# A change to a kernel

A Trainium2 kernel in Tile. Each change is traced through the code before it is run; then its result is given, and at the end why.

## The inputs

From the reference program:

~~~python
D_MODEL = 1024
BATCH = 1
SEQ = 1024
DEPTH = 2
N_MIXERS = 2
PLE_DIM = 256
CONV_DIM = D_MODEL
CONV_WIDTH = 31
HEAD_DIM = 64
HEADS_PER_GROUP = 8
DILATION_GROUPS = ((128, 1), (512, 4), (2048, 16))
N_GROUPS = len(DILATION_GROUPS)
QKV_DIM = N_GROUPS * HEADS_PER_GROUP * HEAD_DIM
ATTN_OUT_DIM = HEADS_PER_GROUP * HEAD_DIM
BLOCK = 128
ROPE_THETA = 500000.0
ROT_DIM = HEAD_DIM // 4
EPS = 1e-6
NEG_INF = -1e30
N_CONV_LAYERS = (DEPTH + 1) // 2
N_ATTN_LAYERS = DEPTH // 2
OUT_SCALE = (2.0 * DEPTH) ** -0.5
PLE_SCALE = 0.5
DEPTH_2 = 1
GRID_W = 64
NA_HEADS = 8
NA_HEAD_DIM = 64
NA_WIDTH = NA_HEADS * NA_HEAD_DIM
NA_ROWS = 8
NA_COLS = 16
RET_HEADS = 4
RET_QK_DIM = 64
RET_V_DIM = 2 * RET_QK_DIM
RET_QK_WIDTH = RET_HEADS * RET_QK_DIM
RET_V_WIDTH = RET_HEADS * RET_V_DIM
RET_CHUNK = 128
ROPE_BASE = 10000.0
MIX_WIDTH = NA_WIDTH + RET_V_WIDTH
IN_WIDTH = 3 * NA_WIDTH + 2 * RET_QK_WIDTH + 2 * RET_V_WIDTH
D_FF = 4 * D_MODEL
NEG = -1e30
F32 = jnp.float32
def setup_inputs(seed=0):
    out = dict(first_inputs(seed))
    for name, value in second_inputs(seed + 1).items():
        if name != "x":
            out[name + "_2"] = value
    return out
def setup_inputs(seed=0):
    import zlib
    import numpy as np
    out = dict(_drawn_inputs(seed))
    spreads = {}
    factors = {'norm_g': 8.0,
     'conv_dw_b': 6.37,
     'conv_ln_g': 8.0,
     'conv_ln_b': 8.0,
     'attn_q_norm': 8.0,
     'attn_k_norm': 8.0,
     'ple_norm_g': 64.0,
     'na_rpb_2': 200.0,
     'ret_norm_gain_2': 51.17,
     'norm_mix_2': 10.303,
     'norm_mlp_2': 51.744,
     'norm_final_2': 19.182}
    for name, (base, spread) in spreads.items():
        noise = np.random.default_rng([zlib.crc32(name.encode()), seed]).standard_normal(out[name].shape)
        drawn = base * np.exp(spread * noise) if base else spread * noise
        out[name] = __import__('jax').numpy.asarray(drawn.astype(out[name].dtype))
    for name, factor in factors.items():
        out[name] = (out[name] * factor).astype(out[name].dtype)
    return out
~~~

## The kernel

This version passes the check below. Parts that the changes do not touch are left out, as marked.

~~~python
import math
from contextlib import ExitStack
import numpy as np
import concourse.bass as bass
import concourse.tile as tile
from concourse import mybir
from concourse.masks import make_identity
F32 = mybir.dt.float32
FR = mybir.dt.float32r
BF = mybir.dt.bfloat16
I32 = mybir.dt.int32
AF = mybir.ActivationFunctionType
ALU = mybir.AluOpType
AX = mybir.AxisListType
PSUM = bass.MemoryType.PSUM
P = 128
S = 1024
D = 1024
KT = D // P
NT = S // P
EPS = 1e-6
NEG = -1e30
TAPS = 31
PAD = TAPS - 1
POOL_TAPS = 11
W_SIZE = 1024
W_PAIRS = 5
V_LG, V_LB, V_DB, N_VEC = range(4)
G_N0, G_P0, G_N1, G_P1, G_MIX, G_MLP, G_FIN = range(7)
class Kern:
    def __init__(self, tc, A):
        self.tc, self.nc, self.A = tc, tc.nc, A
        self.uid = 0
        self.dma_rr = 0
    def nm(self, s):
        self.uid += 1
        return f"{s}_{self.uid}"
    def pool(self, ctx, name, side=None, space=None, bufs=1):
        kw = dict(name=name, bufs=bufs, reuse_waits="tile")
        if side is not None:
            kw["side"] = side
        if space is not None:
            kw["space"] = space
        return ctx.enter_context(self.tc.tile_pool(**kw))
    def t(self, pool, shape, dt, tag, bufs=1):
        return pool.tile(shape, dt, tag=tag, name=self.nm(tag), bufs=bufs)
    def split(self, hi, lo, src, hi_eng="act", lo_eng="dve"):
        nc = self.nc
        if hi_eng == "act":
            nc.scalar.activation(hi, src, AF.Copy)
        elif hi_eng == "dve":
            nc.vector.tensor_copy(hi, src)
        else:
            nc.gpsimd.tensor_copy(hi, src)
        eng = nc.vector if lo_eng == "dve" else nc.gpsimd
        eng.tensor_tensor(out=lo, in0=src, in1=hi.bitcast(F32), op=ALU.subtract)
    def mm(self, *shape):
        return self.t(self.psm, list(shape) or [P, 512], F32, "mm", 2)
    def tr(self, *shape):
        return self.t(self.psm, list(shape) or [P, 4, P], F32, "tr", 2)
    def split_ps(self, hi, lo, src, scale=1.0):
        self.nc.scalar.activation(hi, src, AF.Copy, scale=scale)
        if scale == 1.0:
            self.nc.vector.tensor_tensor(out=lo, in0=src, in1=hi.bitcast(F32), op=ALU.subtract)
        else:
            self.nc.vector.scalar_tensor_tensor(out=lo, in0=src, scalar=scale, in1=hi.bitcast(F32),
                                                op0=ALU.mult, op1=ALU.subtract)
    def wpieces(self, src, kt, n, hi_eng="act", lo_eng="dve"):
        nc = self.nc
        per = W_SIZE // n
        got = []
        for k0 in range(0, kt, per):
            kk = min(per, kt - k0)
            st = self.t(self.wpool, [P, W_SIZE], F32, "ws", 2)
            nc.sync.dma_start(st[:, : kk * n], src[:, k0 * n : (k0 + kk) * n])
            pool, bufs = self.wpool, W_PAIRS
            if self.w_turn >= W_PAIRS:
                pool, bufs = self.wmore, self.n_more
            self.w_turn = (self.w_turn + 1) % (W_PAIRS + self.n_more)
            hi = self.t(pool, [P, W_SIZE], FR, "wh", bufs)
            lo = self.t(pool, [P, W_SIZE], FR, "wl", bufs)
            self.split(hi[:, : kk * n], lo[:, : kk * n], st[:, : kk * n], hi_eng, lo_eng)
            for k in range(kk):
                got.append((hi[:, k * n : (k + 1) * n], lo[:, k * n : (k + 1) * n]))
        return got
    def mm3(self, out, stat, mov, first, last):
        nc = self.nc
        (sh, sl), (mh, ml) = stat, mov
        nc.tensor.matmul(out, sh, mh, start=first, stop=False)
        nc.tensor.matmul(out, sh, ml, start=False, stop=False)
        nc.tensor.matmul(out, sl, mh, start=False, stop=last)
    def more_weights(self, ctx, n):
        self.n_more, self.w_turn = n, 0
        self.wmore = self.pool(ctx, self.nm("wmore"), side="left") if n else None
    def rstd(self, pool, ssq, n, width, tag="rstd"):
        nc = self.nc
        r = self.t(pool, [P, n], F32, tag, 4)
        nc.gpsimd.tensor_scalar(out=r, in0=ssq, scalar1=1.0 / width, scalar2=EPS, op0=ALU.mult, op1=ALU.add)
        nc.gpsimd.tensor_tensor(out=r, in0=r, in1=self.mhalf[:, :n], op=ALU.pow)
        return r
    def gain(self, pool, n, bufs=2):
        g = self.t(pool, [P, D], F32, "gain", bufs)
        self.nc.scalar.dma_start(g, self.A["gains"][n : n + 1, :].to_broadcast([P, D]))
        return g
    def normed(self, pool, x, gain, junk=None, bufs=2):
        nc = self.nc
        junk = self.t(*(junk or (pool, [P, D], BF, "junk", 1)))
        ssq = self.t(pool, [P, 1], F32, "ssq", 4)
        nc.scalar.activation(junk, x, AF.Square, accum_out=ssq)
        r = self.rstd(pool, ssq, 1, D, "rx")
        h = self.t(pool, [P, D], F32, "h", bufs)
        nc.vector.scalar_tensor_tensor(out=h, in0=x, scalar=r, in1=gain, op0=ALU.mult, op1=ALU.mult)
        return h
    def turn(self, h, hi, lo):
        nc = self.nc
        kt = h.shape[1] // P
        for k0 in range(0, kt, 4):
            kk = min(4, kt - k0)
            pt = self.tr()
            for k in range(kk):
                nc.tensor.transpose(pt[:, k, :], h[:, (k0 + k) * P : (k0 + k + 1) * P], self.ident)
            self.split_ps(hi(k0, kk), lo(k0, kk), pt[:, :kk, :])
    def full_dst(self, T, i):
        def g(k, kk):
            return T[:, k, i * P : (i + 1) * P] if kk == 1 else T[:, k : k + kk, i * P : (i + 1) * P]
        return g
    def tile_dst(self, T):
        def g(k, kk):
            return T[:, k, :] if kk == 1 else T[:, k : k + kk, :]
        return g
    def newH(self):
        return (self.t(self.hpool, [P, KT, S], FR, "Hh"), self.t(self.hpool, [P, KT, S], FR, "Hl"))
    def norm_into(self, pool, x, H, i, gain, junk=None):
        h = self.normed(pool, x, gain, junk)
        self.turn(h, self.full_dst(H[0], i), self.full_dst(H[1], i))
    def setup(self, ctx):
        nc, A = self.nc, self.A
# ... lines 138 to 145 left out
        self.psm = self.pool(ctx, "psm", space=PSUM)
        self.mhalf = self.t(c, [P, 16], F32, "mhalf")
        nc.gpsimd.memset(self.mhalf, -0.5)
def ple_proj(K, l, pp, pl):
    nc, A = K.nc, K.A
    w = [K.wpieces(A["ple_w_proj"][l, n], 2, 512) for n in range(2)]
    for i in range(NT):
        pi = K.t(pl, [P, 256], F32, "p", 2)
        nc.sync.dma_start(pi, A["p"][l, i * P : (i + 1) * P, :])
        ph = K.t(pl, [P, 2, P], FR, "ph", 2)
        pq = K.t(pl, [P, 2, P], FR, "pq", 2)
        K.turn(pi, K.tile_dst(ph), K.tile_dst(pq))
        for n in range(2):
            out = K.mm()
            for k in range(2):
                K.mm3(out, (ph[:, k, :], pq[:, k, :]), w[n][k], k == 0, k == 1)
            o = K.t(pl, [P, 512], F32, "sig", 3)
            nc.scalar.activation(o, out, AF.Copy)
            nc.sync.dma_start(pp[l][i * P : (i + 1) * P, n * 512 : (n + 1) * 512], o)
def layer0_segment(K, x_in, x1, x2, pp, zt, sg):
    with ExitStack() as ctx:
        K.more_weights(ctx, 3)
        pl = K.pool(ctx, "l0", side="right")
        ps = K.pool(ctx, "ps0", space=PSUM)
        conv_part(K, x_in, zt, sg, pp, pl, ps)
        return conv_out_part(K, x_in, zt, sg, pp, x1, x2, pl, ps)
def conv_part(K, x_in, zt, sg, pp, pl, ps):
    nc, A = K.nc, K.A
    H = K.newH()
    gn = K.gain(pl, G_N0)
    for i in range(NT):
        xi = K.t(pl, [P, D], F32, "x", 3)
        (nc.sync if i % 2 else nc.scalar).dma_start(xi, x_in[i * P : (i + 1) * P, :])
        K.norm_into(pl, xi, H, i, gn)
    dw = K.t(pl, [P, 8 * TAPS], F32, "dw")
    nc.scalar.dma_start(dw, A["dw"])
    def chan_gemm(w, n):
        out = K.mm()
        for k in range(KT):
            c = slice(n * 512, (n + 1) * 512)
            K.mm3(out, w[k], (H[0][:, k, c], H[1][:, k, c]), k == 0, k == KT - 1)
        return out
    ys = {}
    def ab(m):
        wb = K.wpieces(A["conv_w_in"][8 + m], KT, P)
        wa = K.wpieces(A["conv_w_in"][m], KT, P)
        y = K.t(pl, [P, PAD + S], F32, "y", 4)
        ys[m] = y
        nc.gpsimd.memset(y[:, :PAD], 0.0)
        for n in range(2):
            pb = chan_gemm(wb, n)
            sb = K.t(pl, [P, 512], F32, "sig", 3)
            nc.scalar.activation(sb, pb, AF.Sigmoid)
            pa = chan_gemm(wa, n)
            nc.vector.tensor_tensor(out=y[:, PAD + n * 512 : PAD + (n + 1) * 512], in0=pa, in1=sb, op=ALU.mult)
    def conv(m):
        y = ys.pop(m)
        acc = K.t(ps, [P, S], F32, "acc", 2)
        zp = K.t(pl, [P, S], F32, "pp", 2)
        nv = TAPS - POOL_TAPS
        for j in range(nv, TAPS):
            wj = dw[:, m * TAPS + j : m * TAPS + j + 1]
            if j == nv:
                nc.scalar.activation(zp, y[:, j : j + S], AF.Copy, scale=wj)
            else:
                tmp = K.t(pl, [P, S], F32, "x", 3)
                nc.scalar.activation(tmp, y[:, j : j + S], AF.Copy, scale=wj)
                nc.gpsimd.tensor_tensor(out=zp, in0=zp, in1=tmp, op=ALU.add)
        for j in range(nv):
            wj = dw[:, m * TAPS + j : m * TAPS + j + 1]
            if j == 0:
                nc.vector.tensor_scalar(out=acc, in0=y[:, j : j + S], scalar1=wj,
                                        scalar2=K.vec[:, V_DB * 8 + m : V_DB * 8 + m + 1],
                                        op0=ALU.mult, op1=ALU.add)
            else:
                nc.vector.scalar_tensor_tensor(out=acc, in0=y[:, j : j + S], scalar=wj, in1=acc,
                                               op0=ALU.mult, op1=ALU.add)
        nc.vector.tensor_tensor(out=zp, in0=acc, in1=zp, op=ALU.add)
        nc.sync.dma_start(zt[m], zp)
    def gate(m):
        w = K.wpieces(A["conv_w_in"][16 + m], KT, P)
        for n in range(2):
            pg = chan_gemm(w, n)
            g = K.t(pl, [P, 512], F32, "sig", 3)
            nc.scalar.activation(g, pg, AF.Silu)
            nc.sync.dma_start(sg[m][:, n * 512 : (n + 1) * 512], g)
    todo = [(ab, m) for m in range(8)] + [(gate, m) for m in range(8)] + [(lambda l: ple_proj(K, l, pp, pl), 0)]
    lead = {0: 3, 1: 4, 2: 5, 3: 7, 4: 9, 5: 11, 6: 13, 7: 16}
    n = 0
# ... lines 235 to 238 left out
        conv(m)
    for f, a in todo[n:]:
        f(a)
class TokPhase:
    def __init__(self, K, w_src, kt, prep, done, pl, tags=("ah", "al")):
        self.K, self.w_src, self.kt, self.prep_f, self.done = K, w_src, kt, prep, done
        self.pl, self.tags = pl, tags
        self.act, self.w = {}, None
    def load(self):
        if self.w is None:
            self.w = [self.K.wpieces(self.w_src[n], self.kt, 512) for n in range(2)]
    def prep(self, i):
        K = self.K
        hi, lo = [K.t(self.pl, [P, self.kt, P], FR, t, 2 if self.tags[0] != self.tags[1] else 4) for t in self.tags]
        self.act[i] = (hi, lo, self.prep_f(i, hi, lo))
    def gemm(self, i):
        K = self.K
        self.load()
        hi, lo, more = self.act.pop(i)
        outs = []
        for n in range(2):
            out = K.mm()
            for k in range(self.kt):
                K.mm3(out, (hi[:, k, :], lo[:, k, :]), self.w[n][k], k == 0, k == self.kt - 1)
            outs.append(out)
        self.done(i, outs, more)
def run_tok(phases, ahead=2, fill=None):
    seq = [(p, i) for p in phases for i in range(NT)]
    for n in range(min(ahead, len(seq))):
        seq[n][0].prep(seq[n][1])
    if fill is not None:
        fill()
    for n, (p, i) in enumerate(seq):
        p.load()
        if n + ahead < len(seq):
            q, j = seq[n + ahead]
            q.prep(j)
        p.gemm(i)
def ple_phase(K, l, x1, x2, pp, gcol, pl, sh=None, **kw):
    nc, A = K.nc, K.A
    gp, gn = K.gain(pl, G_P0 if l == 0 else G_P1), K.gain(pl, gcol)
    junk = (sh, [P, D], BF, "h", 2) if sh else None
    def prep(i, hi, lo):
        xi = K.t(pl, [P, D], F32, "x", 3)
        nc.sync.dma_start(xi, x1[i * P : (i + 1) * P, :])
        ppi = K.t(sh, [P, D], F32, "x", 2) if sh else K.t(pl, [P, D], F32, "pp", 2)
        nc.sync.dma_start(ppi, pp[l][i * P : (i + 1) * P, :])
        h = K.normed(pl, xi, gp, junk)
        K.turn(h, K.tile_dst(hi), K.tile_dst(lo))
        return xi, ppi
    def done(i, outs, more):
        xi, ppi = more
        for n, out in enumerate(outs):
            c = slice(n * 512, (n + 1) * 512)
            s = K.t(sh or pl, [P, 512], F32, "sig", 3)
            nc.scalar.activation(s, out, AF.Sigmoid)
            nc.gpsimd.tensor_tensor(out=s, in0=s, in1=ppi[:, c], op=ALU.mult)
            nc.vector.tensor_tensor(out=xi[:, c], in0=xi[:, c], in1=s, op=ALU.add)
        nc.sync.dma_start(x2[i * P : (i + 1) * P, :], xi)
        if i == 0:
            ph.H = K.newH()
        K.norm_into(pl, xi, ph.H, i, gn, junk)
    ph = TokPhase(K, A["ple_w_gate"][l], KT, prep, done, pl, **kw)
    return ph
def residual(K, i, outs, x_old, x_new, pl, bufs=3):
    nc = K.nc
    xi = K.t(pl, [P, D], F32, "x", bufs)
    nc.sync.dma_start(xi, x_old[i * P : (i + 1) * P, :])
    for n, out in enumerate(outs):
        c = slice(n * 512, (n + 1) * 512)
        nc.vector.tensor_tensor(out=xi[:, c], in0=out, in1=xi[:, c], op=ALU.add)
    if x_new is not None:
        nc.sync.dma_start(x_new[i * P : (i + 1) * P, :], xi)
    return xi
def conv_out_part(K, x_in, zt, sg, pp, x1, x2, pl, ps):
    nc, A = K.nc, K.A
    def prep(i, hi, lo):
        z = K.t(pl, [P, KT, P], F32, "h", 2)
        g = K.t(pl, [P, KT, P], F32, "pp", 2)
        c = slice(i * P, (i + 1) * P)
        nc.sync.dma_start(z, zt.rearrange("m p t -> p m t")[:, :, c])
        nc.sync.dma_start(g, sg.rearrange("m p t -> p m t")[:, :, c])
        pt = K.t(ps, [P, KT, P], F32, "acc", 2)
        for m in range(KT):
            nc.tensor.transpose(pt[:, m, :], z[:, m, :], K.ident)
        st = K.t(pl, [P, 2, 6], F32, "st", 2)
        for n in range(2):
            nc.vector.bn_stats(st[:, n, :], pt[:, 4 * n : 4 * n + 4, :].rearrange("p a b -> p (a b)"))
        mv = K.t(pl, [P, 2], F32, "mv", 2)
        nc.vector.bn_aggr(mv, st.rearrange("p a b -> p (a b)"))
        r = K.rstd(pl, mv[:, 1:2], 1, 1.0, "rln")
        zn = K.t(pl, [P, KT, P], F32, "h", 2)
        nc.vector.tensor_scalar(out=zn, in0=pt, scalar1=mv[:, 0:1], scalar2=r,
                                op0=ALU.subtract, op1=ALU.mult)
        t = K.t(pl, [P, KT, P], F32, "x", 3)
        for k0 in range(0, KT, 4):
            pb = K.tr()
            for k in range(4):
                nc.tensor.transpose(pb[:, k, :], zn[:, k0 + k, :], K.ident)
            for k in range(4):
                m = k0 + k
                nc.scalar.activation(t[:, m, :], pb[:, k, :], AF.Silu,
                                     scale=K.vec[:, V_LG * 8 + m : V_LG * 8 + m + 1],
                                     bias=K.vec[:, V_LB * 8 + m : V_LB * 8 + m + 1])
        nc.vector.tensor_tensor(out=t, in0=t, in1=g, op=ALU.mult)
        K.split(hi, lo, t)
    def done(i, outs, more):
        residual(K, i, outs, x_in, x1, pl)
    def fill():
        ple_proj(K, 1, pp, pl)
    a = TokPhase(K, A["conv_w_out"], KT, prep, done, pl, tags=("y", "y"))
    b = ple_phase(K, 0, x1, x2, pp, G_N1, pl, tags=("y", "y"))
    run_tok([a, b], fill=fill)
    return b.H
DIL = (1, 4, 16)
ROT = 16
INV_FREQ = [float(v) for v in (np.float32(1.0) / np.power(np.float32(500000.0), np.arange(0, 16, 2, dtype=np.float32) / np.float32(16)))]
TWO_PI = 2.0 * math.pi
RND = 12582912.0
def two_pi_parts():
    a = np.float32(6.28125)
    b = np.float32(np.frombuffer((np.array([TWO_PI - float(a)], np.float32).view(np.uint32) & np.uint32(0xFFFFF000)).tobytes(), np.float32)[0])
    c = np.float32(TWO_PI - float(a) - float(b))
    return float(a), float(b), float(c)
def rope_tables(K, pl, sh):
# ... lines 364 to 368 left out
    nc.vector.tensor_copy(pf, pi)
    ang = K.t(sh, [P, 8, 24], F32, "sig", 3)
    for f in range(8):
        nc.vector.tensor_scalar(out=ang[:, f, :], in0=pf, scalar1=INV_FREQ[f], scalar2=None, op0=ALU.mult)
    trig = []
    pa, pb, pc = two_pi_parts()
    for which in range(2):
        shift = 0.25 if which == 0 else 0.0
        q = K.t(sh, [P, 8, 24], F32, "h", 2)
        r = K.t(pl, [P, 8, 24], F32, "trig", 2)
        nc.vector.tensor_scalar(out=q, in0=ang, scalar1=1.0 / TWO_PI, scalar2=shift, op0=ALU.mult, op1=ALU.add)
        nc.vector.tensor_scalar(out=q, in0=q, scalar1=RND, scalar2=None, op0=ALU.add)
        nc.vector.tensor_scalar(out=q, in0=q, scalar1=-RND, scalar2=None, op0=ALU.add)
        nc.vector.scalar_tensor_tensor(out=r, in0=q, scalar=-pa, in1=ang, op0=ALU.mult, op1=ALU.add)
        nc.vector.scalar_tensor_tensor(out=r, in0=q, scalar=-pb, in1=r, op0=ALU.mult, op1=ALU.add)
        nc.vector.scalar_tensor_tensor(out=r, in0=q, scalar=-pc, in1=r, op0=ALU.mult, op1=ALU.add)
        if which == 0:
            nc.vector.tensor_scalar(out=r, in0=r, scalar1=math.pi / 2, scalar2=None, op0=ALU.add)
        nc.vector.tensor_scalar(out=r, in0=r, scalar1=3.1415925, scalar2=-3.1415925, op0=ALU.min, op1=ALU.max)
        nc.scalar.activation(r, r, AF.Sin)
        trig.append(r)
    cos, sin = trig
    gn = K.t(pl, [P, 2, 64], F32, "qkg")
    nc.sync.dma_start(gn, A["qk_gain"])
    TC = K.t(pl, [P, 24, 2, 16], F32, "TC")
    TS = K.t(pl, [P, 24, 2, 16], F32, "TS")
    bc = lambda ap: ap.unsqueeze(1).to_broadcast([P, 24, 8])
    for w in range(2):
        c3 = cos.rearrange("p f n -> p n f")
        s3 = sin.rearrange("p f n -> p n f")
        nc.vector.tensor_tensor(out=TC[:, :, w, 0:8], in0=c3, in1=bc(gn[:, w, 0:8]), op=ALU.mult)
        nc.vector.tensor_tensor(out=TC[:, :, w, 8:16], in0=c3, in1=bc(gn[:, w, 8:16]), op=ALU.mult)
        nc.vector.tensor_tensor(out=TS[:, :, w, 8:16], in0=s3, in1=bc(gn[:, w, 0:8]), op=ALU.mult)
        nc.vector.scalar_tensor_tensor(out=TS[:, :, w, 0:8], in0=s3, scalar=-1.0, in1=bc(gn[:, w, 8:16]),
                                       op0=ALU.mult, op1=ALU.mult)
    return gn, TC, TS
def attn_segment(K, H, y_dram, sh):
    nc, tc, A = K.nc, K.tc, K.A
    passes = [(0, 0), (2, 0), (1, 0), (1, 1), (2, 1), (0, 1)]
    last = {0: 1, 1: 0}
    gdram = {p: tc.dram_tile([S, 264], F32, name=f"go{p[0]}{p[1]}") for p in passes if last[p[1]] != p[0]}
    with ExitStack() as ctx:
        K.more_weights(ctx, 3)
        pl = K.pool(ctx, "attn", side="right")
        ps = K.pool(ctx, "ps2", space=PSUM)
        mask01 = K.t(pl, [P, 384], F32, "mask01")
        nc.sync.dma_start(mask01, A["mask01"])
        mask2 = K.t(pl, [P, P], F32, "mask2")
        nc.sync.dma_start(mask2, A["mask2"])
        masks = [mask01, mask01, mask2]
        gn, TC, TS = rope_tables(K, pl, sh)
        KRh = K.t(pl, [P, 2, 4, P], FR, "KRh")
        KRl = K.t(pl, [P, 2, 4, P], FR, "KRl")
        def tokens(g, s):
            if g == 2:
                return slice(s, S, 8)
            if g == 1:
                return slice(s // 2 + 512 * (s % 2), 512 * (s % 2 + 1), 4)
            return slice(s * P, (s + 1) * P)
        def stat(g, s):
            return lambda k: (H[0][:, k, tokens(g, s)], H[1][:, k, tokens(g, s)])
        def stage_a(c, g, hh, s, w):
            st = stat(g, s)
            slot = c["n"] % 4
            qk = K.mm()
            for k in range(KT):
                K.mm3(qk, st(k), w[0][k], k == 0, k == KT - 1)
            vv = K.mm(P, 4, 64)
            for k in range(KT):
                K.mm3(vv, st(k), w[1][k], k == 0, k == KT - 1)
            sq = K.t(sh, [P, 512], F32, "sig", 3)
            nc.scalar.activation(sq, qk, AF.Square)
            ssq = K.t(pl, [P, 8], F32, "ssq8", 3)
            nc.vector.tensor_reduce(out=ssq, in_=sq.rearrange("p (h d) -> p h d", h=8), op=ALU.add, axis=AX.X)
            r = K.rstd(pl, ssq, 8, 64, "r8")
            qn = K.t(sh, [P, 2, 4, 64], F32, "h", 2)
            nc.vector.tensor_tensor(out=qn.rearrange("p g h d -> p (g h) d"), in0=qk.rearrange("p (h d) -> p h d", h=8),
                                    in1=r.unsqueeze(2).to_broadcast([P, 8, 64]), op=ALU.mult)
            V = K.t(pl, [P, 4, P], FR, "V", 4)
            nc.scalar.activation(V[:, :, 0:64], vv, AF.Copy)
            nc.vector.tensor_tensor(out=V[:, :, 64:128], in0=vv, in1=V[:, :, 0:64].bitcast(F32), op=ALU.subtract)
            i = g * 8 + s
            tb = lambda T, a, b: T[:, i, :, a:b].unsqueeze(2).to_broadcast([P, 2, 4, b - a])
            t2 = K.t(pl, [P, 2, 4, 16], F32, "rot", 2)
            nc.gpsimd.tensor_tensor(out=t2[:, :, :, 0:8], in0=qn[:, :, :, 8:16], in1=tb(TS, 0, 8), op=ALU.mult)
            nc.gpsimd.tensor_tensor(out=t2[:, :, :, 8:16], in0=qn[:, :, :, 0:8], in1=tb(TS, 8, 16), op=ALU.mult)
            nc.gpsimd.tensor_tensor(out=qn[:, :, :, 0:16], in0=qn[:, :, :, 0:16], in1=tb(TC, 0, 16), op=ALU.mult)
            nc.gpsimd.tensor_tensor(out=qn[:, :, :, 0:16], in0=qn[:, :, :, 0:16], in1=t2, op=ALU.add)
            nc.gpsimd.tensor_tensor(out=qn[:, :, :, 16:64], in0=qn[:, :, :, 16:64],
                                    in1=gn[:, :, 16:64].unsqueeze(2).to_broadcast([P, 2, 4, 48]), op=ALU.mult)
            pt = K.tr()
            qf = qn.rearrange("p g h d -> p (g h d)")
            for j in range(4):
                nc.tensor.transpose(pt[:, j, :], qf[:, j * P : (j + 1) * P], K.ident)
            Qh = K.t(pl, [P, 2, P], FR, "Qh", 2)
            Ql = K.t(pl, [P, 2, P], FR, "Ql", 2)
            K.split_ps(Qh, Ql, pt[:, 0:2, :])
            K.split_ps(KRh[:, :, slot, :], KRl[:, :, slot, :], pt[:, 2:4, :])
            return dict(Q=(Qh, Ql), V=V, slot=slot)
        def stage_b(c, g, hh, s, cur, prev):
            slot = cur["slot"]
            if prev is None:
                nb, vs = 1, [cur["V"]]
                mk = masks[g][:, 128:256] if g < 2 else masks[g]
                kk = lambda T, a, pr: T[64 * a : 64 * a + 64, pr, slot, :]
            elif slot > 0:
                nb, vs = 2, [prev["V"], cur["V"]]
                mk = masks[g][:, 0:256]
                kk = lambda T, a, pr: T[64 * a : 64 * a + 64, pr, slot - 1 : slot + 1, :]
            else:
                nb, vs = 2, [cur["V"], prev["V"]]
                mk = masks[g][:, 128:384]
                kk = lambda T, a, pr: T[64 * a : 64 * a + 64, pr, 0:4:3, :]
            nk = nb * P
            if g == last[hh]:
                G = K.t(sh, [P, D], F32, "x", 2)[:, : 3 * 264].rearrange("p (n d) -> p n d", n=3)
                for n, o in enumerate(o for o in range(3) if o != g):
                    nc.sync.dma_start(G[:, 1 + n, :], gdram[o, hh][tokens(g, s), :])
                go = G[:, 0, :]
            else:
                go = K.t(pl, [P, 264], F32, "G", 2)
            o_ps = K.t(ps, [P, 4, P], F32, "o", 1)
            for pr in range(2):
                pe = K.t(pl, [P, 2, 256], F32, "pe", 3)
                sps = [K.t(ps, [P, 256], F32, "s", 2) for _ in range(2)]
                for a in range(2):
                    qh, ql = cur["Q"][0][64 * a : 64 * a + 64, pr, :], cur["Q"][1][64 * a : 64 * a + 64, pr, :]
                    K.mm3(sps[a][:, :nk], (qh, ql), (kk(KRh, a, pr), kk(KRl, a, pr)), True, True)
                for a in range(2):
                    h = 2 * pr + a
                    nc.vector.tensor_tensor_reduce(out=pe[:, a, :nk], in0=sps[a][:, :nk], in1=mk, scale=-0.125, scalar=3e38,
                                                   op0=ALU.add, op1=ALU.min, accum_out=go[:, 256 + h : 257 + h])
                    nc.scalar.activation(pe[:, a, :nk], pe[:, a, :nk], AF.Exp, scale=-1.0,
                                         bias=go[:, 256 + h : 257 + h], accum_out=go[:, 260 + h : 261 + h])
                pt = K.t(ps, [P, 2, 2, P], F32, "pt", 1)
                for a in range(2):
                    for b in range(nb):
                        nc.tensor.transpose(pt[:, a, b, :], pe[:, a, b * P : (b + 1) * P], K.ident)
                Th = K.t(sh, [P, 2, 2, P], FR, "ah", 2)
                Tl = K.t(sh, [P, 2, 2, P], FR, "al", 2)
                K.split_ps(Th[:, :, :nb, :], Tl[:, :, :nb, :], pt[:, :, :nb, :])
                for a in range(2):
                    h = 2 * pr + a
                    for b in range(nb):
                        nc.tensor.matmul(o_ps[:, h, :], Th[:, a, b, :], vs[b][:, h, :], start=b == 0, stop=False)
                        nc.tensor.matmul(o_ps[:, h, 0:64], Tl[:, a, b, :], vs[b][:, h, 0:64], start=False, stop=b == nb - 1)
            tmp = K.t(pl, [P, 4, 64], F32, "otmp", 2)
            nc.scalar.activation(tmp, o_ps[:, :, 64:128], AF.Copy)
            nc.vector.tensor_tensor(out=go[:, 0:256].rearrange("p (h d) -> p h d", h=4), in0=o_ps[:, :, 0:64], in1=tmp, op=ALU.add)
            if g == last[hh]:
                combine(g, hh, s, G)
            else:
                nc.sync.dma_start(gdram[g, hh][tokens(g, s), :], go)
        def combine(g, hh, s, G):
            nm = G[:, :, 256:260]
            mn = K.t(pl, [P, 4], F32, "cmn", 2)
            nc.vector.tensor_reduce(out=mn, in_=nm.rearrange("p g h -> p h g"), op=ALU.min, axis=AX.X)
            e = K.t(pl, [P, 3, 4], F32, "ce", 2)
            nc.vector.tensor_tensor(out=e, in0=mn.unsqueeze(1).to_broadcast([P, 3, 4]), in1=nm, op=ALU.subtract)
            nc.scalar.activation(e, e, AF.Exp)
            d = K.t(pl, [P, 3, 4], F32, "cd", 2)
            nc.vector.tensor_tensor(out=d, in0=e, in1=G[:, :, 260:264], op=ALU.mult)
            z = K.t(pl, [P, 4], F32, "cz", 2)
            nc.vector.tensor_reduce(out=z, in_=d.rearrange("p g h -> p h g"), op=ALU.add, axis=AX.X)
            nc.vector.reciprocal(z, z)
            nc.vector.tensor_tensor(out=e, in0=e, in1=z.unsqueeze(1).to_broadcast([P, 3, 4]), op=ALU.mult)
            for n in range(3):
                v = G[:, n, 0:256].rearrange("p (h d) -> p h d", h=4)
                nc.gpsimd.tensor_tensor(out=v, in0=v, in1=e[:, n, :].unsqueeze(2).to_broadcast([P, 4, 64]), op=ALU.mult)
            y = K.t(pl, [P, 256], F32, "y", 2)
            nc.vector.tensor_tensor(out=y, in0=G[:, 0, 0:256], in1=G[:, 1, 0:256], op=ALU.add)
            nc.vector.tensor_tensor(out=y, in0=y, in1=G[:, 2, 0:256], op=ALU.add)
            nc.sync.dma_start(y_dram[tokens(g, s), hh * 256 : (hh + 1) * 256], y)
        c = {"n": 0}
        steps = [(g, hh, s) for g, hh in passes for s in range(NT)]
        ws = {}
        def weights(g, hh):
            if (g, hh) not in ws:
                ws.clear()
                a = A["attn_w_qkv"][g * 2 + hh]
                ws[(g, hh)] = K.wpieces(a[:, : KT * 512], KT, 512), K.wpieces(a[:, KT * 512 :], KT, 256)
            return ws[(g, hh)]
        def run_a(n):
            g, hh, s = steps[n]
            r = stage_a(c, g, hh, s, weights(g, hh))
            c["n"] += 1
            return r
        done = {0: run_a(0)}
        for n, (g, hh, s) in enumerate(steps):
            if n + 1 < len(steps):
                done[n + 1] = run_a(n + 1)
            has_prev = (g == 0 and s > 0) or (g == 1 and s % 2 == 1)
            stage_b(c, g, hh, s, done[n], done[n - 1] if has_prev else None)
            done.pop(n - 1, None)
def attn_out_segment(K, H, y_dram, pp, x2, x3, x4, sh):
    nc, A = K.nc, K.A
    with ExitStack() as ctx:
        K.more_weights(ctx, 3)
        pl = K.pool(ctx, "tok1", side="right")
        wg = K.wpieces(A["attn_w_gate"], KT, 512)
        def prep(i, hi, lo):
            y = K.t(sh, [P, 512], F32, "h", 2)
            t = slice(i * P, (i + 1) * P)
            nc.sync.dma_start(y, y_dram[t, :])
            out = K.mm()
            for k in range(KT):
                K.mm3(out, (H[0][:, k, t], H[1][:, k, t]), wg[k], k == 0, k == KT - 1)
            g = K.t(sh, [P, 512], F32, "sig", 3)
            nc.scalar.activation(g, out, AF.Silu)
            nc.vector.tensor_tensor(out=y, in0=y, in1=g, op=ALU.mult)
            K.turn(y, K.tile_dst(hi), K.tile_dst(lo))
        def done(i, outs, more):
            residual(K, i, outs, x2, x3, pl)
        a = TokPhase(K, A["attn_w_out"], 4, prep, done, sh)
        b = ple_phase(K, 1, x3, x4, pp, G_MIX, pl, sh)
        run_tok([a, b])
        return b.H
NA_BAND = (0, 8, 24, 32)
def decay_tables(K, pl):
    nc, A = K.nc, K.A
    z = K.t(pl, [P, 8], F32, "z")
    nc.sync.dma_start(z, A["decay"])
    cv = K.t(pl, [P, 4], F32, "cvec")
    nc.sync.dma_start(cv, A["ret_idx"])
    diff = K.t(pl, [P, 2, P], F32, "raw", 2)
    nc.sync.dma_start(diff, A["ret_diff"])
    e = K.t(pl, [P, 8], F32, "dec_e")
    nc.scalar.activation(e, z, AF.Exp)
    ts = lambda out, a, s1, s2, o0, o1: nc.vector.tensor_scalar(out=out, in0=a, scalar1=s1, scalar2=s2, op0=o0, op1=o1)
    tt = lambda out, a, b, op: nc.vector.tensor_tensor(out=out, in0=a, in1=b, op=op)
    new = lambda n: K.t(pl, [P, 8], F32, n)
    es, s, s2, a, b, m = new("es"), new("ss"), new("s2"), new("sa"), new("sb8"), new("sm")
    nc.vector.tensor_scalar(out=es, in0=e, scalar1=0.5, scalar2=None, op0=ALU.min)
    ts(a, es, -1.0, 2.0, ALU.mult, ALU.add)
    nc.vector.reciprocal(a, a)
    tt(s, es, a, ALU.mult)
    tt(s2, s, s, ALU.mult)
    nc.vector.memset(a, 1.0 / 19.0)
    for n in range(17, 0, -2):
        tt(a, a, s2, ALU.mult)
        nc.vector.tensor_scalar(out=a, in0=a, scalar1=1.0 / n, scalar2=None, op0=ALU.add)
    tt(a, a, s, ALU.mult)
    nc.vector.tensor_scalar(out=a, in0=a, scalar1=-2.0, scalar2=None, op0=ALU.mult)
    ts(b, e, -1.0, 1.0, ALU.mult, ALU.add)
    nc.vector.tensor_scalar(out=b, in0=b, scalar1=1e-30, scalar2=None, op0=ALU.max)
    nc.scalar.activation(b, b, AF.Ln)
    nc.vector.tensor_scalar(out=m, in0=e, scalar1=0.5, scalar2=None, op0=ALU.is_gt)
    lg = new("lg")
    tt(b, b, a, ALU.subtract)
    tt(b, b, m, ALU.mult)
    tt(lg, a, b, ALU.add)
    DT = K.t(pl, [P, 4, P], F32, "DT")
    for h in range(4):
        nc.vector.tensor_scalar(out=DT[:, h, :], in0=diff[:, 1, :], scalar1=lg[:, 4 + h : 5 + h], scalar2=None, op0=ALU.mult)
# ... lines 623 to 625 left out
    nc.vector.tensor_scalar(out=DT, in0=DT, scalar1=0.125, scalar2=None, op0=ALU.mult)
    xi = K.t(pl, [P, 4, 2], F32, "xi")
    ze = K.t(pl, [P, 4, 2], F32, "ze")
    cd = K.t(pl, [P, 4], F32, "cd")
    for d in range(2):
        l = lg[:, 4 * d : 4 * d + 4]
        nc.vector.tensor_scalar(out=xi[:, :, d], in0=l, scalar1=cv[:, d : d + 1], scalar2=None, op0=ALU.mult)
        nc.vector.tensor_scalar(out=ze[:, :, d], in0=l, scalar1=cv[:, 2 + d : 3 + d], scalar2=None, op0=ALU.mult)
        nc.vector.tensor_scalar(out=cd[64 * d : 64 * d + 64, :], in0=lg[64 * d : 64 * d + 64, 4 * d : 4 * d + 4],
                                scalar1=128.0, scalar2=None, op0=ALU.mult)
    nc.scalar.activation(xi, xi, AF.Exp)
    nc.scalar.activation(ze, ze, AF.Exp)
    nc.vector.tensor_scalar(out=ze, in0=ze, scalar1=0.125, scalar2=None, op0=ALU.mult)
    nc.scalar.activation(cd, cd, AF.Exp)
    return DT, xi, ze, cd
def mix_segment(K, H, mix, sgd):
    nc, tc, A = K.nc, K.tc, K.A
    nvd = tc.dram_tile([S, 8, P], FR, name="nvd")
    nqd = tc.dram_tile([4, 2, 2, P, S], FR, name="nqd")
    with ExitStack() as ctx:
        K.more_weights(ctx, 0)
        ev = K.pool(ctx, "ev", side="left")
        ps = K.pool(ctx, "ps4", space=PSUM)
        w = {}
        def tok_gemm(name, i):
            if name not in w:
                w[name] = K.wpieces(A[name], KT, 512)
            out = K.mm()
            t = slice(i * P, (i + 1) * P)
            for k in range(KT):
                K.mm3(out, (H[0][:, k, t], H[1][:, k, t]), w[name][k], k == 0, k == KT - 1)
            return out
        def nv(i):
            out = tok_gemm("w_in2_nv", i).rearrange("p (h d) -> p h d", h=8)
            v = K.t(ev, [P, 8, 2, 64], FR, "ev", 2)
            K.split_ps(v[:, :, 0, :], v[:, :, 1, :], out)
            nc.gpsimd.dma_start(nvd[i * P : (i + 1) * P], v.rearrange("p h x d -> p h (x d)"))
        def nqk(pr, which, n):
# ... lines 664 to 671 left out
            if which == 0:
                v = lambda x: e[:, x, :].rearrange("p (b r c) -> p b r c", b=4, r=8)
                K.split_ps(v(0), v(1), out.rearrange("p (r b c) -> p b r c", r=8, b=4))
            else:
                K.split_ps(e[:, 0, :], e[:, 1, :], out, 0.125)
            nc.gpsimd.dma_start(nqd[pr, which].rearrange("x p t -> p x t")[:, :, c], e)
        def rgate(half, i):
            name = f"rg{half}"
            if name not in w:
                w[name] = K.wpieces(A["w_in2_rg"][half], KT, 256)
            out = K.mm(P, 256)
            t, c = slice(i * P, (i + 1) * P), slice(half * 256, (half + 1) * 256)
            for k in range(KT):
                K.mm3(out, (H[0][:, k, t], H[1][:, k, t]), w[name][k], k == 0, k == KT - 1)
            g = K.t(ev, [P, 256], F32, "ev", 2)
            nc.scalar.activation(g, out, AF.Copy)
            nc.sync.dma_start(sgd[t, c], g)
# ... lines 689 to 691 left out
        def fill(n):
            for _ in range(min(n, len(todo))):
                f, a = todo.pop(0)
                f(*a)
# ... lines 696 to 700 left out
        for pr in range(4):
            mine = (nqks[pr + 1] if pr < 3 else []) + [rgs.pop(0) for _ in range(len(steps[pr]) - (4 if pr < 3 else 0))]
            plan.append(dict(zip(steps[pr], mine)))
        with ExitStack() as c2:
            neighbourhood(K, mix, nvd, nqd, plan, K.pool(c2, "na", side="right"), ps)
def retention(K, mix, tok_gemm, fill, pl, ps):
    nc, tc, A = K.nc, K.tc, K.A
    DT, xi, ze, cd = decay_tables(K, pl)
    cs = K.t(pl, [P, 2, NT, 32], F32, "cs")
    nc.sync.dma_start(cs, A["ret_trig"])
# ... lines 711 to 752 left out
    for n in range(1, NT):
        for d in range(2):
            rows = slice(64 * d, 64 * d + 64)
            i, before = (n, n - 1) if d == 0 else (NT - 1 - n, NT - n)
            for h in range(4):
                nc.vector.scalar_tensor_tensor(out=kv[i][rows, h, :], in0=kv[before][rows, h, :], scalar=cd[rows, h : h + 1],
                                               in1=kv[i][rows, h, :], op0=ALU.mult, op1=ALU.add)
    def zeros():
        z = K.t(pl, [P, 4, P], F32, "raw", 2)
        nc.gpsimd.memset(z, 0.0)
        return z
    fill(2)
    for i in range(NT):
# ... lines 766 to 768 left out
        nc.gpsimd.tensor_tensor(out=qx, in0=qk[i][:, 0:4, :].unsqueeze(2).to_broadcast([P, 4, 2, 64]),
                                in1=xi.unsqueeze(3).to_broadcast([P, 4, 2, 64]), op=ALU.mult)
        th = K.t(pl, [P, 8, P], FR, "rth", 2)
        tl = K.t(pl, [P, 8, P], FR, "rtl", 2)
# ... lines 773 to 783 left out
        for a in range(2):
            nc.vector.tensor_tensor(out=sd[:, a::2, :], in0=sp[a], in1=DT[:, a::2, :], op=ALU.mult)
        sh = K.t(pl, [P, 4, P], FR, "rsh", 2)
        sl = K.t(pl, [P, 4, P], FR, "rsl", 2)
        K.split(sh, sl, sd)
        stt = K.t(pl, [P, 4, 2, P], FR, "Sst", 2)
        for d, src in enumerate((kv[i - 1] if i > 0 else zeros(), kv[i + 1] if i + 1 < NT else zeros())):
            rows = slice(64 * d, 64 * d + 64)
            K.split(stt[rows, :, 0, :], stt[rows, :, 1, :], src[rows], lo_eng="pool")
        r = K.t(pl, [P, 4, P], F32, "rr", 1)
        for hp in range(2):
            o = K.t(ps, [P, 2, 2, P], F32, "o", 2)
            for a in range(2):
                h = 2 * hp + a
                nc.tensor.matmul(o[:, a], sh[:, h, :], v[:, h, :, :], start=True, stop=False)
                nc.tensor.matmul(o[:, a, 0, :], sl[:, h, :], v[:, h, 0, :], start=False, stop=False)
                nc.tensor.matmul(o[:, a], th[:, 4 + h, :], stt[:, h, :, :], start=False, stop=False)
# ... lines 801 to 813 left out
        nc.sync.dma_start(mix[i * P : (i + 1) * P, 512:1024], r)
        fill(2 if i < 5 else 0)
def neighbourhood(K, mix, nvd, nqd, plan, pl, ps):
    nc, tc, A = K.nc, K.tc, K.A
    mixv = mix.rearrange("(r c) f -> r c f", c=64)
    vv = nvd.rearrange("(b r c) h e -> r c b (h e)", b=4, r=4)
    def load(pr):
# ... lines 821 to 826 left out
        VB = K.t(pl, [P, 4, 4, 2 * P], FR, "VB", 2)
        for cb in range(4):
            for row in range(4):
                lo = NA_BAND[cb]
                nc.gpsimd.dma_start(VB[32 * row : 32 * row + 32, cb],
                                    vv[row, lo : lo + 32, :, 2 * pr * P : 2 * (pr + 1) * P])
        return qk, VB
    def attend(pr, got):
        ((qh, ql), (kh, kl)), VB = got
        nxt = None
        for ab in range(2):
# ... lines 838 to 842 left out
            for cb in range(4):
                lo = NA_BAND[cb]
                step = 4 * ab + cb
                if step in plan[pr]:
# ... lines 847 to 852 left out
                for a in range(2):
                    r = slice(64 * a, 64 * a + 64)
                    qv = lambda T: T[r, (4 * ab + cb) * P : (4 * ab + cb + 1) * P]
                    kv = lambda T: T[r].rearrange("p (r c) -> p r c", c=64)[:, 4 * ab : 4 * ab + 12, lo : lo + 32]
                    sp = K.t(ps, [P, 384], F32, "s", 2)
                    K.mm3(sp, (qv(qh), qv(ql)), (kv(kh), kv(kl)), True, True)
# ... lines 859 to 883 left out
def mix_out_segment(K, mix, sgd, x4, x5):
    nc, A = K.nc, K.A
    with ExitStack() as ctx:
        K.more_weights(ctx, 3)
        pl = K.pool(ctx, "tok2", side="right")
        gm = K.gain(pl, G_MLP, 1)
        rgain = K.t(pl, [P, 512], F32, "rgain")
        nc.sync.dma_start(rgain, A["ret_gain"])
        H = K.newH()
        def prep(i, hi, lo):
            y = K.t(pl, [P, D], F32, "y", 2)
            nc.sync.dma_start(y, mix[i * P : (i + 1) * P, :])
            g = K.t(pl, [P, 512], F32, "gs", 2)
            nc.sync.dma_start(g, sgd[i * P : (i + 1) * P, :])
            nc.gpsimd.tensor_tensor(out=y[:, 512:1024], in0=y[:, 512:1024], in1=rgain, op=ALU.mult)
            nc.scalar.activation(g, g, AF.Silu)
            nc.vector.tensor_tensor(out=y[:, 512:1024], in0=y[:, 512:1024], in1=g, op=ALU.mult)
            K.turn(y, K.tile_dst(hi), K.tile_dst(lo))
        def done(i, outs, more):
            xi = residual(K, i, outs, x4, x5, pl)
            K.norm_into(pl, xi, H, i, gm)
        run_tok([TokPhase(K, A["w_out2"], KT, prep, done, pl)])
    return H
def mlp_segment(K, x5, H, out):
    nc, tc, A = K.nc, K.tc, K.A
    with ExitStack() as ctx:
        K.more_weights(ctx, 1)
        pl = K.pool(ctx, "mlp", side="right")
        ps = K.pool(ctx, "ps6", space=PSUM)
        xs = []
        for i in range(NT):
            xi = K.t(pl, [P, D], F32, "xres", NT)
            nc.sync.dma_start(xi, x5[i * P : (i + 1) * P, :])
            xs.append(xi)
        gf = K.gain(pl, G_FIN, 1)
        NF = 4096 // P
# ... lines 920 to 933 left out
        def down(us, f0):
            ws = [K.wpieces(A["w_down"][f0 + j], 1, D)[0] for j in range(len(us))]
            for i in range(NT):
                for n in range(2):
                    c = slice(n * 512, (n + 1) * 512)
                    o = K.t(ps, [P, 512], F32, "acc", 4)
                    for j, (uh, ul) in enumerate(us):
                        t = slice(i * P, (i + 1) * P)
                        K.mm3(o, (uh[:, t], ul[:, t]), (ws[j][0][:, c], ws[j][1][:, c]), j == 0, j == len(us) - 1)
                    nc.vector.tensor_tensor(out=xs[i][:, c], in0=o, in1=xs[i][:, c], op=ALU.add)
        us = [up(0), up(1)]
        for f in range(0, NF, 2):
            nxt = [up(f + 2), up(f + 3)] if f + 2 < NF else None
            down(us, f)
            us = nxt
        for i in range(NT):
            junk = K.t(pl, [P, D], BF, "junk", 1)
            ssq = K.t(pl, [P, 1], F32, "ssq", 4)
            nc.scalar.activation(junk, xs[i], AF.Square, accum_out=ssq)
            r = K.rstd(pl, ssq, 1, D, "rx")
            nc.vector.scalar_tensor_tensor(out=xs[i], in0=xs[i], scalar=r, in1=gf, op0=ALU.mult, op1=ALU.mult)
            nc.sync.dma_start(out[i * P : (i + 1) * P, :], xs[i])
def dump(K, src, out):
    with ExitStack() as c2:
        pl = K.pool(c2, "dump", side="right")
        for i in range(NT):
            o = K.t(pl, [P, D], F32, "o", 2)
            K.nc.sync.dma_start(o[:, :src.shape[1]], src[i * P : (i + 1) * P, :])
            K.nc.sync.dma_start(out[i * P : (i + 1) * P, :src.shape[1]], o[:, :src.shape[1]])
def first_norm(K, x, gcol):
    H = K.newH()
    with ExitStack() as c:
        pl = K.pool(c, "norm", side="right")
        gcol = K.gain(pl, gcol)
        for i in range(NT):
            xi = K.t(pl, [P, D], F32, "x", 2)
            K.nc.scalar.dma_start(xi, x[i * P : (i + 1) * P, :])
            K.norm_into(pl, xi, H, i, gcol)
    return H
def program(tc, A, out, upto=99, start=0):
    K = Kern(tc, A)
    def dram(name, shape):
        return tc.dram_tile(shape, F32, name=name)
    with ExitStack() as ctx:
        K.setup(ctx)
        x0 = A["x"]
        pp = [dram(f"pp{l}", [S, D]) for l in range(2)]
        x1, x2, x3, x4 = [dram(f"x{j}", [S, D]) for j in range(1, 5)]
        y = dram("y", [S, 512])
        if start == 0:
            zt, sg = dram("zt", [KT, P, S]), dram("sg", [KT, P, S])
            H1 = layer0_segment(K, x0, x1, x2, pp, zt, sg)
            if upto == 0:
                return dump(K, x2, out)
        if start == 1:
            H1 = first_norm(K, x0, G_N1)
        if start <= 1:
            with ExitStack() as c2:
                sh = K.pool(c2, "both", side="right")
                attn_segment(K, H1, y, sh)
                if upto == 1:
                    return dump(K, y, out)
                H2 = attn_out_segment(K, H1, y, pp, x2, x3, x4, sh)
        if start == 2:
            H2 = first_norm(K, x0, G_MIX)
            x4 = x0
        mix, sgd = dram("mix", [S, D]), dram("sgd", [S, 512])
        if start <= 2:
# ... lines 1002 to 1005 left out
            H3 = mix_out_segment(K, mix, sgd, x4, x5)
        else:
            H3 = first_norm(K, x0, G_MLP)
            x5 = x0
        mlp_segment(K, x5, H3, out)
def chunked(w, n):
    k, m = w.shape
    return np.ascontiguousarray(
        w.reshape(k // P, P, m // n, n).transpose(2, 1, 0, 3).reshape(m // n, P, (k // P) * n))
def cols(v):
    return np.asarray(v).reshape(8, P).T
def token_order(g, s):
    p = np.arange(P)
    if g == 0:
        return P * s + p
    if g == 1:
        return s // 2 + 4 * (P * (s % 2) + p)
    return s + 8 * p
# ... lines 1024 to 1077 left out
    tiles = []
# ... lines 1079 to 1090 left out
def kernel(**inputs):
    import concourse.bacc as bacc
    from concourse.bass_utils import run_bass_kernel_spmd
    arrays = {"in_" + k: v for k, v in host(inputs).items()}
    nc = bacc.Bacc("TRN2", target_bir_lowering=False, num_devices=1)
    A = {n[3:]: nc.dram_tensor(n, a.shape, mybir.dt.from_np(a.dtype), kind="ExternalInput").ap()
         for n, a in arrays.items()}
    out = nc.dram_tensor("out", (S, D), F32, kind="ExternalOutput").ap()
    with tile.TileContext(nc, schedule_with_timeline_sim=True) as tc:
        program(tc, A, out)
    r = run_bass_kernel_spmd(nc, [arrays], core_ids=[0])
    return r.results[0]["out"].reshape(1, S, D)
~~~

## The check

Each version is built for the chip and then run in the instruction-level simulator with its race detector on. The run must end, and the outputs must be finite and agree with the reference within bounds. A version can fail by a data race, a semaphore race, a deadlock, NaN or inf, wrong values, a read of memory that it has not written, or a refusal by the build. The simulator fills memory that was never written with NaN and refuses most reads of bytes that still belong to an earlier tile. Tile gives a tile its slot at its first write; tiles of one tag take their slots in the order in which the code first writes them, while other ready work may be reordered; a deadlock over slots is found when the kernel is built.

## Change 1, to the kernel above

~~~diff
--- before.py
+++ after.py
@@ -277,13 +277,13 @@
 def ple_phase(K, l, x1, x2, pp, gcol, pl, sh=None, **kw):
     nc, A = K.nc, K.A
     gp, gn = K.gain(pl, G_P0 if l == 0 else G_P1), K.gain(pl, gcol)
-    junk = (sh, [P, D], BF, "h", 2) if sh else None
+    junk = (sh, [P, D], BF, "sig", 3) if sh else None
     def prep(i, hi, lo):
         xi = K.t(pl, [P, D], F32, "x", 3)
         nc.sync.dma_start(xi, x1[i * P : (i + 1) * P, :])
-        ppi = K.t(sh, [P, D], F32, "x", 2) if sh else K.t(pl, [P, D], F32, "pp", 2)
+        ppi = K.t(pl, [P, D], F32, "pp", 2)
         nc.sync.dma_start(ppi, pp[l][i * P : (i + 1) * P, :])
-        h = K.normed(pl, xi, gp, junk)
+        h = K.normed(sh or pl, xi, gp, junk)
         K.turn(h, K.tile_dst(hi), K.tile_dst(lo))
         return xi, ppi
     def done(i, outs, more):
@@ -297,7 +297,7 @@
         nc.sync.dma_start(x2[i * P : (i + 1) * P, :], xi)
         if i == 0:
             ph.H = K.newH()
-        K.norm_into(pl, xi, ph.H, i, gn, junk)
+        K.norm_into(sh or pl, xi, ph.H, i, gn, junk)
     ph = TokPhase(K, A["ple_w_gate"][l], KT, prep, done, pl, **kw)
     return ph
 def residual(K, i, outs, x_old, x_new, pl, bufs=3):
@@ -408,7 +408,7 @@
     last = {0: 1, 1: 0}
     gdram = {p: tc.dram_tile([S, 264], F32, name=f"go{p[0]}{p[1]}") for p in passes if last[p[1]] != p[0]}
     with ExitStack() as ctx:
-        K.more_weights(ctx, 3)
+        K.more_weights(ctx, 2)
         pl = K.pool(ctx, "attn", side="right")
         ps = K.pool(ctx, "ps2", space=PSUM)
         mask01 = K.t(pl, [P, 384], F32, "mask01")
@@ -441,7 +441,7 @@
             ssq = K.t(pl, [P, 8], F32, "ssq8", 3)
             nc.vector.tensor_reduce(out=ssq, in_=sq.rearrange("p (h d) -> p h d", h=8), op=ALU.add, axis=AX.X)
             r = K.rstd(pl, ssq, 8, 64, "r8")
-            qn = K.t(sh, [P, 2, 4, 64], F32, "h", 2)
+            qn = K.t(sh, [P, D], F32, "h", 2)[:, :512].rearrange("p (g h d) -> p g h d", g=2, h=4)
             nc.vector.tensor_tensor(out=qn.rearrange("p g h d -> p (g h) d"), in0=qk.rearrange("p (h d) -> p h d", h=8),
                                     in1=r.unsqueeze(2).to_broadcast([P, 8, 64]), op=ALU.mult)
             V = K.t(pl, [P, 4, P], FR, "V", 4)
@@ -481,7 +481,7 @@
                 kk = lambda T, a, pr: T[64 * a : 64 * a + 64, pr, 0:4:3, :]
             nk = nb * P
             if g == last[hh]:
-                G = K.t(sh, [P, D], F32, "x", 2)[:, : 3 * 264].rearrange("p (n d) -> p n d", n=3)
+                G = K.t(sh, [P, D], F32, "x", 3)[:, : 3 * 264].rearrange("p (n d) -> p n d", n=3)
                 for n, o in enumerate(o for o in range(3) if o != g):
                     nc.sync.dma_start(G[:, 1 + n, :], gdram[o, hh][tokens(g, s), :])
                 go = G[:, 0, :]
@@ -563,7 +563,7 @@
 def attn_out_segment(K, H, y_dram, pp, x2, x3, x4, sh):
     nc, A = K.nc, K.A
     with ExitStack() as ctx:
-        K.more_weights(ctx, 3)
+        K.more_weights(ctx, 2)
         pl = K.pool(ctx, "tok1", side="right")
         wg = K.wpieces(A["attn_w_gate"], KT, 512)
         def prep(i, hi, lo):
@@ -578,7 +578,7 @@
             nc.vector.tensor_tensor(out=y, in0=y, in1=g, op=ALU.mult)
             K.turn(y, K.tile_dst(hi), K.tile_dst(lo))
         def done(i, outs, more):
-            residual(K, i, outs, x2, x3, pl)
+            residual(K, i, outs, x2, x3, sh)
         a = TokPhase(K, A["attn_w_out"], 4, prep, done, sh)
         b = ple_phase(K, 1, x3, x4, pp, G_MIX, pl, sh)
         run_tok([a, b])
~~~

### Trace

1. The diff, hunk by hunk.
 - `ple_phase`: `junk` with `sh` goes from tag "h" (2) to "sig" (3). `ppi` always comes from `pl` "pp" (2). `normed` and `norm_into` take `sh or pl`, so "h", "ssq" and "rx" move to `sh` for layer 1.
 - `attn_segment`: `more_weights(ctx, 3)` becomes 2, so "wh"/"wl" in `wmore` have 2 slots.
 - `stage_a`: `qn` is a view of a [P, D] tile, tag "h" of `sh`.
 - `stage_b`: `G` has tag "x" with 3 slots in place of 2.
 - `attn_out_segment`: `more_weights(ctx, 3)` becomes 2.
 - `residual` there draws "x" (3) from `sh` instead of `pl`.

2. `junk`: [P, 1024] bf16 is 2048 B and "sig" holds [P, 512] fp32, also 2048 B, so the slot does not grow. Does it close a cycle with the `s` tiles? The order of "sig" is junk of prep(i+2), then s0 and s1 of done(i), then the norm junk of done(i). The first needs `xi` i+2, whose "x" slot (3 slots in `pl`) is that of `xi` i-1. That tile is freed by the store and norm of done(i-1), all earlier in the code. The edges point backwards only, so no cycle.

3. `ppi` with 2 slots: prep(i+2) is written in the code before done(i), so its load waits for the `gpsimd` multiplies of done(i). Does done(i) need that load? It reads `ppi` i, `xi` i and the gemm of act i, none of which depends on `ppi` i+2. The wait is only a delay.

4. `qn`: `[:, :512].rearrange("p (g h d) -> p g h d", g=2, h=4)` gives d = 64, the same shape as before. All 512 columns are written by the `tensor_tensor` from `qk` before the rope reads, and `qf` reads only those 512. No unwritten byte is read.

5. Space in the attention segment, per partition in bytes.
 - H: 2 x 32768 = 65536. "ws": 8192. "wh"/"wl" in `wpool`: 40960. `wmore`: 2 x 8192 = 16384.
 - `both`: sig 6144, h 8192, x 12288, ah/al 8192, ssq and rx 4 x 32 each, 256. Sum 35072.
 - `attn`: masks 2048, trig 1536, qkg 512, TC/TS 6144, KRh/KRl 8192, ssq8/r8 224, V 8192, rot 1024, Q 4096, G 2112, pe 6144, otmp 2048, small combine tiles 384, y 2048. Sum 44704.
 - Total 210848, plus identity, vectors and `mhalf` of about 700 and two small index tiles. The Trainium skill's SBUF page gives about 208 KiB usable, 212992 B. The printed part fits by over 1 KiB. Parts of `setup` and `rope_tables` are left out. The net change is +8448 - 8192 = +256 B, so a refusal for space is not shown.

6. Weight slots in `attn_segment`. `W_SIZE` is 1024. `wpieces(..., KT, 512)` has `per` = 2, so 4 pieces; `wpieces(..., KT, 256)` has `per` = 4, so 2 pieces. One pass keeps 6 pieces live and there are now 5 + 2 = 7 slots. The next pass's pieces are made in `run_a`, after every `stage_a` of the old pass, so their waits point at earlier code. This segment runs.

7. Weight slots in `attn_out_segment`, with `w_turn` = 0 at entry. `wg = K.wpieces(A["attn_w_gate"], KT, 512)` makes 4 pieces, turns 0 to 3, in `wpool`. `run_tok` then does prep(0) and prep(1), and `p.load()` makes `attn_w_out`: kt = 4, n = 512, `per` = 2, so 2 pieces for each of 2 halves. These take turn 4 (`wpool`), turns 5 and 6 (`wmore`), then `(6 + 1) % 7` = 0, so the last goes to `wpool` again. That is the sixth tile of a tag with 5 slots. With `n_more` = 3 it would have had turn 7 and the third slot of `wmore`.

8. Can that sixth tile get its slot? All `wpool` slots hold the four `wg` pieces and the first `w_out` piece. `wg` is read in every prep of phase a, the last being prep(7), called at n = 5. The `w_out` piece at turn 4 is read by gemm(0) through gemm(7). Pieces from the previous segment are free by then, so only these five holders count.

9. Can prep(7) run ahead of gemm(0)? gemm(0) computes its second output with `self.w[1][k]`; k = 2 and 3 lie in the blocked piece. Its "mm" tile has been started with k = 0 and 1 and stays held. The "mm" tag has 2 slots and is taken in code order: prep(2), gemm(0) out0, gemm(0) out1, prep(3), gemm(1) out0, gemm(1) out1, prep(4). At best gemm(1) out1 starts as well and is stuck on the same piece, which holds both slots, so the matmuls of prep(4) to prep(7) can never be written. The "ah" and "al" tags point the same way: with 2 slots, act 2 needs act 0 released, and gemm(0) is what releases it.

10. The cycle is therefore: last `w_out` piece waits for a `wpool` slot; the slot waits for `wg` reads in prep(7) (or for gemm(7)); those wait for "mm" and "ah" slots; these wait for gemm(0), which waits for the piece. No reordering breaks it, because eight pieces are needed at once and seven slots exist.

11. Phase b repeats the fault independently. `ple_w_gate[1]` is 2 halves x 4 pieces = 8, and every gemm of b reads all eight. The eighth piece waits for one that gemm(7) still reads, while gemm(0) needs the eighth.

12. Remaining places. `residual` in `sh`: 3 slots, each filled, added and stored inside one `done`, and x3 rows are stored before b loads them. `G` with 3 slots only adds room. Layer 0 passes `sh=None` and keeps its pools and its `more_weights` of 3, so its 8-piece sets still fit.

13. Weighing: the operands, view shapes and writers are sound, and the space sum leaves a small margin with a 256 B growth, which is the only other risk. The fault certain on every schedule is the shortage of weight slots in `attn_out_segment`, 8 pieces against 7. A cycle over slots is found at the build, so the forecast is a deadlock.

Verdict before the run: it deadlocks (chance of passing: 3 in 100).

### Result

The version deadlocked.

~~~text
DeadlockException: Deadlock detected!
Tile wh_2281_11842 (needed by I-11844, InstActivation from kernel.py::50) is waiting for a slot of tag 'wh' of pool 'w' (bufs=5); all of that tag's slots are held by wh_2246_11718, wh_2249_11724, wh_2252_11730, wh_2255_11736, wh_2272_11824.
Tile ws_2366_12390 (needed by I-12391, InstDMACopy from kernel.py::75) is waiting for a slot of tag 'ws' of pool 'w' (bufs=2); all of that tag's slots are held by ws_2280_11840, ws_2363_12384.
Tile x_2318_12121 (needed by I-12122, InstDMACopy from kernel.py::306) is waiting for a slot of tag 'x' of pool 'both' (bufs=3); all of that tag's slots are held by x_2291_11911, x_2300_11981, x_2309_12051.
Tile pp_2390_12436 (needed by I-12437, InstDMACopy from kernel.py::285) is waiting for a slot of tag 'pp' of pool 'tok1' (bufs=2); all of that tag's slots are held by pp_2340_12270, pp_2353_12329.
Tile ah_2283_11846 (needed by I-11883, InstActivation from kernel.py::62) is waiting for a slot of tag 'ah' of pool 'both' (bufs=2); all of that tag's slots are held by ah_2259_11744, ah_2265_11783.
Tile h_2321_12128 (needed by I-12129, InstDMACopy from kernel.py::572) is waiting for a slot of tag 'h' of pool 'both' (bufs=2); all of that tag's slots are held by h_2303_11988, h_2312_12058.
Tile mm_2304_11990 (needed by I-11991, InstMatmult from kernel.py::89) is waiting for a slot of tag 'mm' of pool 'psm' (bufs=2); all of that tag's slots are held by mm_2290_11898, mm_2299_11968.
If the tiles on a line above must be live at the same time, raise bufs= for their tag or give some of them another tag.
  line 1099, in kernel: with tile.TileContext(nc, schedule_with_timeline_sim=True) as tc:
~~~

## Trying a fix

Steps 7 to 11 found this: wh_2281_11842 is step 7's sixth `wpool` piece; its five holders are the four `wg` pieces and turn 4. mm and ah match step 9. Eight slots are needed; `ppi` must share `sh` "x" to pay for the eighth.

~~~diff
--- before.py
+++ after.py
@@ -282,5 +282,5 @@
         xi = K.t(pl, [P, D], F32, "x", 3)
         nc.sync.dma_start(xi, x1[i * P : (i + 1) * P, :])
-        ppi = K.t(pl, [P, D], F32, "pp", 2)
+        ppi = K.t(sh, [P, D], F32, "x", 3) if sh else K.t(pl, [P, D], F32, "pp", 2)
         nc.sync.dma_start(ppi, pp[l][i * P : (i + 1) * P, :])
         h = K.normed(sh or pl, xi, gp, junk)
@@ -564,5 +564,5 @@
     nc, A = K.nc, K.A
     with ExitStack() as ctx:
-        K.more_weights(ctx, 2)
+        K.more_weights(ctx, 3)
         pl = K.pool(ctx, "tok1", side="right")
         wg = K.wpieces(A["attn_w_gate"], KT, 512)
~~~

Both eight-piece sets fit 5 + 3 slots. The third pair costs 8192 B; dropping `tok1` "pp" returns 8192 B, so the segment sums to 211200 B plus about 700, as before change 1. In `sh` "x" the order is `ppi` 0, residual 6, `ppi` 1, residual 7, `ppi` 2: residuals free themselves after their store, so three slots suffice if any free slot is granted. The attention segment's 256 B growth is the remaining risk. Chance of passing: 88 in 100.

The patched version passed the check.

The run confirms the slot repair for the check (no chip run was made). It cures the fault, giving up the smaller weight pool in `attn_out_segment` and layer 1's separate "pp" buffers; `attn_segment` keeps `more_weights(ctx, 2)`. "`ppi` must share `sh` "x"" is too strong only in that it names one way to find the room, and no other was tried. Room did have to be found: by the printed sizes, with "pp" kept the segment sums to 219392 B, above 212992 B. No run tested either hunk alone.

## Why change 1 failed

The deciding rule, from the code and the message: tiles that live together, here 4 + 4 pieces, must not exceed their slots, here 5 + 2, counted also in the pool that the rotation picks. Before the change, `K.more_weights(ctx, 3)` in `attn_out_segment` gave the eighth piece turn 7 and a slot of its own in `wmore`.

On a chip. The build stops while the instructions are being ordered, so no program exists and nothing reaches a chip.

The trace in hindsight. Steps 7 to 10 decided it, and they hold; the message confirms them down to the two held "mm" tiles. Step 5's total of 210848 B and growth of 256 B stand when recounted, but they cover the attention segment alone, where step 6's six pieces fit seven slots. `attn_out_segment` needs its own sum once a third `wmore` pair returns.

Step 11's second shortage, 8 pieces of `ple_w_gate` against 7 slots, follows from the code but was not run on its own. The patched version has 8 slots and lacks it. Step 5 rested partly on left-out lines of `setup` and `rope_tables`; neither run reported a refusal for space.

To carry over. When a change lowers the slot count of a rotating weight pool, count in every segment that uses it the pieces live at once, including a set that outlives the next set's load. Then replay the rotation to see which pool the last piece falls into. Before giving a slot back, sum that segment's space again, since the change may have spent the freed bytes elsewhere.
